# A change to a kernel

A Trainium2 kernel in raw Bass. Each change is traced through the code before it is run; then its result is given, and at the end why.

## The inputs

From the reference program:

~~~python
D_MODEL = 2048
BATCH = 1
SEQ = 256
DEPTH = 1
PLE_DIM = 256
MIX_WIDTH = D_MODEL
HG_KEY = 128
HG_VAL = 128
HG_WIDTH = MIX_WIDTH // 2
HG_HEADS = HG_WIDTH // HG_KEY
ATT_HEAD_DIM = 128
ATT_WIDTH = MIX_WIDTH - HG_WIDTH
ATT_HEADS = ATT_WIDTH // ATT_HEAD_DIM
DILATED_BRANCHES = ((128, 1), (512, 4), (2048, 16))
ATT_BLOCK = 128
CHUNK = 64
D_FF = 5632
CONV_WIDTH = 3
EPS = 1e-6
IN_SIZES = (HG_WIDTH, HG_WIDTH, HG_WIDTH, HG_WIDTH, ATT_WIDTH, ATT_WIDTH, ATT_WIDTH)
IN_COLS = sum(IN_SIZES)
MEM_LEN = 256
HEAD_DIM = 128
N_CONV_GROUPS = 4
CONV_W = N_CONV_GROUPS * HEAD_DIM
CONV_K = 31
N_FOX_HEADS = 8
FOX_W = N_FOX_HEADS * HEAD_DIM
N_MEM_HEADS = 4
MEM_W = N_MEM_HEADS * HEAD_DIM
MIX_W = CONV_W + FOX_W + MEM_W
Q_BLOCK = 128
FORGET_BIAS_INIT = 2.0
D_IN = 3 * CONV_W + 4 * FOX_W + N_FOX_HEADS + 2 * MEM_W
_drawn_inputs = setup_inputs
def setup_inputs(seed=0):
    out = dict(first_inputs(seed))
    for name, value in second_inputs(seed + 1).items():
        if name != "x":
            out[name + "_2"] = value
    return out
def setup_inputs(seed=0):
    import zlib
    import numpy as np
    out = dict(_drawn_inputs(seed))
    spreads = {}
    factors = {'conv_b': 3.489,
     'mem_2': 3.391,
     'norm_g_2': 4.972,
     'mem_norm_g_2': 8.0,
     'b_f_2': 64.0,
     'conv_b_2': 39.043,
     'conv_ln_g_2': 42.152,
     'conv_ln_b_2': 171.871,
     'w_mem_kv_2': 3.228}
    for name, (base, spread) in spreads.items():
        noise = np.random.default_rng([zlib.crc32(name.encode()), seed]).standard_normal(out[name].shape)
        drawn = base * np.exp(spread * noise) if base else spread * noise
        out[name] = __import__('jax').numpy.asarray(drawn.astype(out[name].dtype))
    for name, factor in factors.items():
        out[name] = (out[name] * factor).astype(out[name].dtype)
    return out
~~~

## The kernel

This version passes the check below. Parts that the changes do not touch are left out, as marked.

~~~python
from contextlib import ExitStack
import numpy as np
import concourse.bass as bass
from concourse import mybir
F32 = mybir.dt.float32
F32R = mybir.dt.float32r
BF16 = mybir.dt.bfloat16
U8 = mybir.dt.uint8
ALU = mybir.AluOpType
ACT = mybir.ActivationFunctionType
AX_X = mybir.AxisListType.X
P = 128
T = 256
D = 2048
KT = D // P
HEADS = 8
MEM_HEADS = 4
GROUPS = 4
# ... lines 19 to 23 left out
NS = 4
EPS = 1e-6
SCALE = float(P) ** -0.5
LEVELS = 8
PARTS = 3
FOX_ROWS = 2 * PARTS * HEADS
# ... lines 30 to 33 left out
G_OUT, U_OUT = 60, 60
# ... lines 35 to 38 left out
G_PG, U_PG = 234, 184
# ... lines 40 to 60 left out
    def link(self, ins):
        self.j += 1
        ins.then_inc(self.sem, 1)
        self.eng.wait_ge(self.sem, self.base + self.j)
# ... lines 65 to 70 left out
def build(nc, a, out):
    with ExitStack() as ctx:
        def sem(name):
            return ctx.enter_context(nc.semaphore(name))
# ... lines 75 to 92 left out
        ident = sb("ident", [P, P])
        ones = sb("ones", [P, P])
        bfox = sb("bfox", [FOX_ROWS, 1])
# ... lines 96 to 98 left out
        rstd = sb("rstd", [P, T])
# ... lines 100 to 105 left out
        mult = sb("mult", [P, 3 * P], BF16)
# ... lines 107 to 115 left out
        KB = 1024
# ... lines 117 to 120 left out
        xs_mix = big[:, 0:KT, :]
# ... lines 122 to 168 left out
        xs_h = big[:, 0:KT, :]
        pe_out = over("pe_out", big_at, 32 * KB, [P, KT, T])
        pg_x = over("pg_x", big_at, 48 * KB, [P, 2, T])
# ... lines 172 to 197 left out
        fs = work2("fs", [P, 4 * P])
        fpT = work2("fpT", [P, 4 * P])
        both_rows = work2("both_rows", [2 * FOX_ROWS, FOX_ROWS])
        fo = work2("fo", [P, T])
        zf = work2("zf", [FOX_ROWS, T])
        z1 = work2("z1", [FOX_ROWS, T])
        z2 = work2("z2", [FOX_ROWS, T])
        one8 = work2("one8", [FOX_ROWS, T])
        fox_rows = work2("fox_rows", [FOX_ROWS, 2 * HEADS + 2 + PARTS])
        cc = work2("cc", [FOX_ROWS, T])
        cpos = work2("cpos", [FOX_ROWS, T // 2])[:, :].bitcast(BF16)
        cneg = work2("cneg", [FOX_ROWS, T // 2])[:, :].bitcast(BF16)
        cpart = [work2(f"cpart{n}", [FOX_ROWS, T // 2])[:, :].bitcast(BF16) for n in range(2)]
# ... lines 211 to 217 left out
        ps = ctx.enter_context(nc.psum_tensor("ps", [P, 2, 2 * T], F32))
        ps_lev = ctx.enter_context(nc.psum_tensor("ps_lev", [P, 2, 2, T], F32))
        ps_sc = ctx.enter_context(nc.psum_tensor("ps_sc", [P, 2 * T], F32))
        ps_t = ctx.enter_context(nc.psum_tensor("ps_t", [P, 2 * T], F32))
        bank_a = ctx.enter_context(nc.psum_tensor("bank_a", [P, 2 * T], F32))
        ps_a, ps_cross = bank_a[:, 0:T], bank_a[:, T:T + P]
        bank_b = ctx.enter_context(nc.psum_tensor("bank_b", [P, 2 * T], F32))
# ... lines 225 to 231 stand in the diff
        S = {}
        def s(name):
            if name not in S:
                S[name] = sem(name)
            return S[name]
        once = {name: (kind, n + 1) for kind, names in (
# ... lines 238 to 242 left out
            ("vector_made", ("x_halved", "h1_halved", "wfg_ready", "z_abs", "usq_ready", "cs_ready")),
            ("scalar_made", ("wfg_split", "z_exp", "z_ln", "cl_sig", "h4_last_sq")),
        ) for n, name in enumerate(names)}
        def event(name):
            kind, n = once[name]
            return s(kind), n
# ... lines 249 to 259 left out
        w_hi, w_lo, w_used = sem("w_hi"), sem("w_lo"), sem("w_used")
        part_made, small_ready, out_free = sem("part_made"), sem("small_ready"), sem("out_free")
# ... lines 262 to 265 left out
        def output_made(eng, g, o, last, before):
            eng.wait_ge(*((w_used, g + 1) if o == last else (part_made, before + o + 1)))
# ... lines 268 to 283 left out
        def by_tile(t, first, tile, m, inner=1):
# ... lines 285 to 294 left out
        def _(sp):
            def load(g, source, slot):
                if not (isinstance(g, int) and g < NS):
                    sp.wait_ge(w_used, g - (NS - 1))
# ... lines 299 to 307 left out
            def constant(dst, name, done="consts_in"):
                full = tuple(slice(None) for _ in dst.shape)
                sp.dma_start(dst[full], a[name]).then_inc(s(done), 16)
# ... lines 311 to 338 left out
            sp.wait_ge(w_used, G_DOWN)
# ... lines 340 to 352 left out
        def _(act):
            chain = Chain(act, scalar_step)
            link = chain.link
            def hi(start, i, per, j, cells=KT):
                slot = (start + j) % NS
                act.wait_ge(w_landed[slot], i * (16 * per // NS) + 16 * ((start + j) // NS + 1))
                act.activation(whi[:, slot, 0:cells * P], stage[:, slot, 0:cells * P], ACT.Copy).then_inc(w_hi, 1)
            def evac(u, b, ahead=0, bank=None):
                act.wait_ge(w_used, u + ahead + 1)
                act.wait_ge(out_free, u + 1)
                act.activation(small[:, b, :], (ps[:, b, :] if bank is None else bank)[:, T:2 * T], ACT.Copy).then_inc(small_ready, 1)
            def inverse_root(t, waits, done):
                act.wait_ge(*waits)
                link(act.activation(t, t, ACT.Ln))
                act.activation(t, t, ACT.Exp, scale=-0.5).then_inc(done, 1)
            def ln_ahead():
                act.preload_act_table(ACT.Ln)
            def norm(t, name, sums):
                act.wait_ge(*event(name + "_summed"))
                link(act.activation(t, sums, ACT.Ln, scale=1.0 / D, bias=eps[:, 0:1]))
                act.activation(t, t, ACT.Exp, scale=-0.5).then_inc(event(name + "_norm")[0], 1)
            def split_hi(dst, src, done, scale=1.0):
                act.activation(dst, src, ACT.Copy, scale=scale).then_inc(step(done, 0)[0] if done in steps else s(done), 1)
            for n in range(KT // 2):
                act.dma_start(x_in[:, x_pair(n)], a["x_turned"][:, x_pair(n)]).then_inc(s(x_done(n)), 16)
            act.wait_ge(out_free, FIRST)
# ... lines 379 to 394 left out
            def attention_turned(n):
                wait(act, "p_turned", n + 1)
                act.activation(pT[:, :], ps_t[:, 0:3 * P], ACT.Copy).then_inc(s("pT_ready"), 1)
            def attention_out(n):
                wait(act, "att_out", n + 1)
                act.activation(xs_mix[:, bass.ds(HEADS + n, 1), 0:T], ps_b.unsqueeze(1), ACT.Copy).then_inc(s("att_hi"), 1)
            def recurrence_out(n):
                wait(act, "o_done", 2 * n + 2)
                act.activation(xs_mix[:, bass.ds(n, 1), 0:T], osb[:, :].unsqueeze(1), ACT.Copy).then_inc(s("o_hi"), 1)
            def tanh(e, x, lin, done, i, scale=1.0):
                wait(act, lin, i + 1)
                act.activation(e[:, :], x[:, :], ACT.Tanh, scale=scale).then_inc(s(done), 1)
            def turned(dst, ready, done, i):
                wait(act, ready, i + 1)
                act.activation(dst[:, :, :], ps_t[:, 0:T].rearrange("p (a b) -> p a b", a=2), ACT.Copy).then_inc(s(done), 1)
            def attention_exp(i):
                wait(act, "att_max", i + 1)
                act.activation(sm[:, 0:P], sm[:, 0:P], ACT.Exp, bias=cols[:, 2:3]).then_inc(s("att_exp"), 1)
                act.activation(sm[:, P:3 * P], sm[:, P:3 * P], ACT.Exp, bias=cols[:, 3:4]).then_inc(s("att_exp"), 1)
# ... lines 414 to 469 left out
            def mixers_head(i, before, memory=True, behind=0):
# ... lines 471 to 487 left out
                evac(u + 5, 1 - behind)
# ... lines 489 to 494 left out
                evac(u + 6, behind)
# ... lines 496 to 501 left out
                if memory:
                    evac(u + 7, 1 - behind)
# ... lines 504 to 513 left out
                chain.leave(HEADS - 4)
            mixers_head(HEADS - 2, HEADS - 3, memory=False)
            mixers_head(HEADS - 1, HEADS - 2, memory=False, behind=1)
            attention_turned(HEADS - 1)
# ... lines 518 to 529 stand in the diff
                    hi(G_OUT + 4, i, 4, j + 3)
            norm(rstd[:, :], "mixed", ps_a)
            def split_h1(c):
                act.wait_ge(*step("h1_made", c + 1))
# ... lines 534 to 537 left out
            for c in range(QUARTERS):
                evac(U_FILL + c, c % 2)
# ... lines 540 to 543 left out
            def first_tap(block, b):
                w = [vec[:, bass.ds(V["conv"] + 4 * block + c, 1)] for c in (2, 3)]
                act.wait_ge(s("up_ready"), block + 1)
                act.activation(cy[:, b, :], upb[:, b, 2:T + 2], ACT.Identity, scale=w[0], bias=w[1])\
# ... lines 548 to 551 left out
            def mlp_pairs(i, first=False, last=False):
                for q in range(2):
                    u = U_UP + 4 * i + 2 * q
                    pair = 2 * i + q
                    if first and not q:
                        hi(G_UP, 0, 4, 3)
                        for n, bank in enumerate(wide_banks):
                            act.wait_ge(w_used, u + n + 1)
                            act.wait_ge(out_free, u + n + 1)
                            act.activation(small[:, n, :], bank[:, T:2 * T], ACT.Copy).then_inc(small_ready, 1)
                        evac(u + 2, 0)
# ... lines 563 to 592 left out
            def down_pair(i, last=False):
                for j in range(8):
                    if j % 4 == 3:
                        act.wait_ge(w_used, G_DOWN + 8 * i + j + 1)
                        act.wait_ge(out_free, U_DOWN + 2 * i + j // 4 + 1)
                        act.activation(small[:, j // 4, :], ps[:, j // 4, T:2 * T], ACT.Copy).then_inc(small_ready, 1)
                    if last and j == 7:
                        ln_ahead()
                        act.wait_ge(out_free, U_DOWN + KT + 2)
# ... lines 602 to 610 left out
            def keep(pairs):
                for p in pairs:
                    o = 2 * p + 1
                    output_made(act, G_PE + o // 8, o % 8, 7, o // 8 * 7)
                    act.activation(pe_out[:, 2 * p:2 * p + 2, :], pair_banks[p % len(pair_banks)].rearrange("p (a b) -> p a b", a=2),
                                   ACT.Copy).then_inc(s("pe_kept"), 1)
            def split_h2(n):
                act.wait_ge(*step("h2_made", n + 1))
# ... lines 619 to 633 stand in the diff
                act.activation(act_a[:, bass.ds(k, 1), 0:T], h[:, bass.ds(k, 1), :], ACT.Copy,
                               scale=column("norm_g_2", k)).then_inc(s("xs_n_hi"), 1)
# ... lines 636 to 642 stand in the diff
                    act.activation(pg_s[:, j % 2, :], pg_x[:, j % 2, :], ACT.Sigmoid).then_inc(s("pg_sig"), 1)
                    if j or not first:
                        split_h3(k - 1)
            gate_blocks(0, first=True)
# ... lines 647 to 650 left out
            for n in range(GROUPS):
                u = U_CONV + 2 * n
                evac(u, 0, G_PG - U_PG)
                hi(G_CONV, 0, 0, 2 * n + 3)
                evac(u + 1, 1, G_PG - U_PG)
                if n == 0:
# ... lines 657 to 672 stand in the diff
            def fox_out(n):
                wait(act, "fo_done", n + 1)
                act.activation(xs_y[:, bass.ds(GROUPS + n, 1), 0:T], fo[:, :].unsqueeze(1), ACT.Copy).then_inc(s("fo_hi"), 1)
            def tap_column(tap, k):
                return vec[:, bass.ds(V["taps"] + k * TAPS + tap, 1)]
            def first_taps():
                act.wait_ge(s("u_ready"), GROUPS)
                for k in range(GROUPS):
                    act.activation(uc[:, k, :], upad[:, k, 0:T], ACT.Identity, scale=tap_column(0, k),
                                   bias=column("conv_b_2", k)).then_inc(s("product_made"), 1)
            def tap_products(i, j):
# ... lines 684 to 686 left out
                for k in range(GROUPS):
                    act.activation(made[:, k:k + 1, :], upad[:, k:k + 1, bass.ds(4 * i + j, T)], ACT.Copy,
                                   scale=tap_column(4 * i + j, k)).then_inc(s("product_made"), 1)
            def fox_head(i, before=None):
                u = U_FOX + 4 * i
                evac(u, 0, G_PG - U_PG)
                hi(G_FOX, i, 4, 3)
                if before is None:
# ... lines 695 to 697 left out
                evac(u + 1, 1, G_PG - U_PG)
                hi(G_FOX, i, 4, 4)
                if before is None:
# ... lines 701 to 715 left out
                act.activation(fge[:, :], fgx[:, :], ACT.Tanh, scale=0.5).then_inc(s("fg_tanh"), 1)
# ... lines 717 to 719 left out
                act.activation(fs[:, 0:P], fs[:, 0:P], ACT.Exp, bias=cols[:, 10:11], accum_out=cols[:, 12:13]).then_inc(s("fox_exp"), 1)
                act.activation(fs[:, P:3 * P], fs[:, P:3 * P], ACT.Exp, bias=cols[:, 11:12], accum_out=cols[:, 13:14]).then_inc(s("fox_exp"), 1)
# ... lines 722 to 726 left out
            def memory_turned(n):
                act.wait_ge(s("mp_turned"), n + 1)
                act.activation(fpT[:, :], ps_t[:, :], ACT.Copy).then_inc(s("mpT_ready"), 1)
            def memory_out(n):
                act.wait_ge(s("mo_done"), n + 1)
                act.activation(xs_y[:, GROUPS + HEADS + n, 0:T], fo[:, :], ACT.Copy).then_inc(s("mo_hi"), 1)
            for n in range(MEM_HEADS):
# ... lines 734 to 747 left out
                act.activation(fge[:, :], fgx[:, :], ACT.Tanh, scale=0.5).then_inc(s("mg_tanh"), 1)
                act.wait_ge(s("mv_turned"), n + 1)
                act.activation(fvtok[:, :, :], ps_b.rearrange("p (a b) -> p a b", a=2), ACT.Copy).then_inc(s("mvtok_ready"), 1)
            act.wait_ge(s("cl_ready"), GROUPS)
            act.activation(usq[:, :, :], uc[:, :, :], ACT.Tanh, scale=0.5).then_inc(event("cl_sig")[0], 1)
            for k in range(GROUPS):
# ... lines 754 to 763 left out
                act.activation(usq[:, k, :], sg_c[:, k, :], ACT.Tanh, scale=0.5).then_inc(s("cg_sig"), 1)
# ... lines 765 to 777 left out
            act.wait_ge(w_used, N_BLOCKS)
            act.activation(sq4[:, 1, :], ps[:, 1, 0:T], ACT.Square).then_inc(event("h4_last_sq")[0], 1)
            norm(rstd[:, :], "h4", ps_a)
        @block.vector
        def _(dve):
            chain = Chain(dve, vector_step)
            link = chain.link
            def lo(start, i, per, j, cells=KT):
                dve.wait_ge(w_hi, i * per + (start + j + 1))
                slot = (start + j) % NS
                part = slice(0, cells * P)
                dve.tensor_tensor(wlo[:, slot, part], stage[:, slot, part], whi[:, slot, part].bitcast(F32),
                                  ALU.subtract).then_inc(w_lo, 1)
            def add(u, b, dst=None, bank=None):
                dve.wait_ge(small_ready, u + 1)
                dve.tensor_tensor(tmp[:, b, :] if dst is None else dst, (ps[:, b, :] if bank is None else bank)[:, 0:T], small[:, b, :],
                                  ALU.add).then_inc(out_free, 1)
            def scaled(u, b, dst, done, by=None, factor=None):
                dve.wait_ge(out_free, u + 3)
                by = rstd[:, :] if by is None else by
                if factor is None:
                    dve.tensor_tensor(dst, tmp[:, b, :], by, ALU.mult).then_inc(s(done), 1)
# ... lines 800 to 802 left out
            def queries_scaled(u, b):
                dve.wait_ge(out_free, u + 3)
# ... lines 805 to 811 left out
            dve.memset(dummy[:, :], 0.0).then_inc(out_free, FIRST)
            dve.memset(warm[:, :], 0.0).then_inc(out_free, 2)
# ... lines 814 to 836 left out
            dve.tensor_tensor(wlo[:, 3, :], stage[:, 3, :], whi[:, 3, :].bitcast(F32), ALU.subtract).then_inc(w_lo, FIRST + 1)
            dve.wait_ge(s("consts_in"), 7 * 16)
            middle, half, ex = cols[:, 16:24], cols[:, 24:32], cols[:, 8:16]
# ... lines 840 to 865 left out
            def attention_split(n):
                wait(dve, "att_hi", n + 1)
                dve.tensor_tensor(xs_mix[:, bass.ds(HEADS + n, 1), T:2 * T], ps_b.unsqueeze(1),
                                  xs_mix[:, bass.ds(HEADS + n, 1), 0:T].bitcast(F32), ALU.subtract).then_inc(s("att_split"), 1)
# ... lines 870 to 874 left out
            def recurrence_split(n):
                wait(dve, "o_hi", n + 1)
                dve.tensor_tensor(xs_mix[:, bass.ds(n, 1), T:2 * T], osb[:, :].unsqueeze(1),
                                  xs_mix[:, bass.ds(n, 1), 0:T].bitcast(F32), ALU.subtract).then_inc(s("mix_done"), 1)
            diag = sT[:, :].rearrange("p (c t) -> p c t", c=3)[:, 0:3:2, :]
            def place_levels(i, levels):
                for n in levels:
# ... lines 882 to 886 left out
                    if n == 0:
                        dst, mask, made = diag, *(x.rearrange("p (c t) -> p c t", c=2) for x in (lmask[:, n, :], made))
                    else:
                        m = 2 ** (n - 1)
                        dst, mask = query_half(sT[:, :], m, 2 * P), query_half(lmask[:, n, :], m)
                        made = made[:, 0:P].rearrange("p (c b m) -> p c b m", c=2, m=m)
                    dve.copy_predicated(dst, mask, made).then_inc(s("lev_used"), 1)
# ... lines 894 to 923 left out
            def first_head():
                u = U_MIX
                dve.tensor_tensor(hfx[:, :], first_outputs[0], rstd[:, :], ALU.mult).then_inc(s("hf_lin"), 1)
                dve.scalar_tensor_tensor(out=hqx[:, :], in0=first_outputs[1], scalar=0.5, in1=rstd[:, :],
                                         op0=ALU.mult, op1=ALU.mult).then_inc(s("hq_lin"), 1)
                dve.tensor_tensor(iT[:, :], first_outputs[2], rstd[:, :], ALU.mult).then_inc(s("i_ready"), 1)
# ... lines 930 to 994 left out
            def mixers_head(i, before, memory=True, behind=0):
# ... lines 996 to 1032 left out
                if memory:
                    add(u + 7, 1 - behind, dst=mkv[:, bass.ds(i, 1), :].squeeze(1))
# ... lines 1035 to 1045 left out
            mixers_head(HEADS - 1, HEADS - 2, memory=False, behind=1)
            recurrence_gated(HEADS - 1)
            lo(G_MIX - 3, HEADS - 1, 8, 9)
# ... lines 1049 to 1058 stand in the diff
                    lo(G_OUT + 4, i, 4, j + 3)
            dve.wait_ge(*step("mixed_gain", KT))
            dve.wait_ge(*event("mixed_norm"))
            by_norm = rstd[:, :].unsqueeze(1).to_broadcast([P, KT // QUARTERS, T])
# ... lines 1063 to 1075 left out
            for c, kept in enumerate((0, 1, HEADS - 2, HEADS - 1)):
                if c < QUARTERS - 1:
                    scaled_by_norm(mixed, c + 1)
                add(U_FILL + c, c % 2, dst=mkv[:, kept, :])
# ... lines 1080 to 1104 left out
            def mlp_pairs(i, first=False, last=False):
                for q in range(2):
                    u = U_UP + 4 * i + 2 * q
                    pair = 2 * i + q
                    if first and not q:
                        for n, bank in enumerate(wide_banks):
                            dve.wait_ge(small_ready, u + n + 1)
                            dve.tensor_tensor(first_up[:, n, :], bank[:, 0:T], small[:, n, :], ALU.add).then_inc(out_free, 1)
# ... lines 1113 to 1160 left out
            def split_h2(n):
                part = y_parts[n]
                dve.wait_ge(s("xs_h_hi"), n + 1)
                dve.tensor_tensor(xs_h[:, part, T:2 * T], h[:, part, :],
                                  xs_h[:, part, 0:T].bitcast(F32), ALU.subtract).then_inc(s("xs_h"), 1)
# ... lines 1166 to 1179 left out
            lo(G_PG, 0, 0, 3)
            dve.wait_ge(s("pe_kept"), KT // 2)
# ... lines 1182 to 1188 left out
                dve.scalar_tensor_tensor(out=act_a[:, bass.ds(k, 1), T:2 * T], in0=h[:, bass.ds(k, 1), :],
                                         scalar=column("norm_g_2", k), in1=act_a[:, bass.ds(k, 1), 0:T].bitcast(F32),
                                         op0=ALU.mult, op1=ALU.subtract).then_inc(s("xs_n"), 1)
# ... lines 1192 to 1198 stand in the diff
                    if j or not first:
                        split_h3(k - 1)
            gate_blocks(0, first=True)
# ... lines 1202 to 1204 left out
                chain.leave(3)
            gated(KT - 1, 1)
            split_h3(KT - 1)
# ... lines 1208 to 1221 stand in the diff
                    dve.wait_ge(*event("h3_norm"))
                    scaled(u, 0, cx[:, 0, :], "ca_lin", factor=0.5)
                    scaled(u + 1, 1, cx[:, 1, :], "cv_lin")
# ... lines 1225 to 1233 left out
                    dve.tensor_tensor(wfg_lo, wfg[:, :, :], wfg_hi.bitcast(F32),
                                      ALU.subtract).then_inc(event("wfg_ready")[0], 1)
                dve.wait_ge(s("cv_sig"), n + 1)
# ... lines 1237 to 1248 stand in the diff
                link(dve.tensor_tensor_scan(cc[:, :], one8[:, :], z2[:, :], 0.0, ALU.mult, ALU.add))
                for n, (whole_c, left) in enumerate(((cc, z1), (z1, z2))):
                    link(dve.tensor_copy(cpart[n], whole_c[:, :]))
                    link(dve.tensor_tensor(left[:, :], whole_c[:, :], cpart[n], ALU.subtract))
                keeps = [fox_rows[:, 2 * HEADS + 2 + n:2 * HEADS + 3 + n] for n in range(PARTS)]
                link(dve.tensor_scalar(cc[:, :], z2[:, :], keeps[2], None, ALU.mult))
                for n in range(2):
                    link(dve.scalar_tensor_tensor(out=cc[:, :], in0=cpart[n], scalar=keeps[n], in1=cc[:, :],
                                                  op0=ALU.mult, op1=ALU.add))
# ... lines 1258 to 1261 left out
            def fox_split(n):
                wait(dve, "fo_hi", n + 1)
                dve.tensor_tensor(xs_y[:, bass.ds(GROUPS + n, 1), T:2 * T], fo[:, :].unsqueeze(1),
                                  xs_y[:, bass.ds(GROUPS + n, 1), 0:T].bitcast(F32), ALU.subtract).then_inc(s("fo_split"), 1)
            def fox_head(i, before=None):
                u = U_FOX + 4 * i
                add(u, 0)
# ... lines 1269 to 1276 stand in the diff
                add(u + 1, 1)
                lo(G_FOX, i, 4, 4)
                scaled(u + 1, 1, fkT[:, :], "fk2_ready")
# ... lines 1280 to 1283 left out
                if before is not None:
# ... lines 1285 to 1288 left out
                link(dve.tensor_tensor(fs[:, 0:3 * P], ps_sc[:, 0:3 * P], bias_fox, ALU.add))
                link(dve.tensor_reduce(cols[:, 8:9], fs[:, 0:P], AX_X, ALU.max))
                link(dve.tensor_reduce(cols[:, 9:10], fs[:, P:3 * P], AX_X, ALU.max))
# ... lines 1292 to 1294 left out
                link(dve.reciprocal(cols[:, 14:16], cols[:, 12:14]))
                dve.tensor_scalar(fs[:, 0:P], fs[:, 0:P], cols[:, 14:15], None, ALU.mult).then_inc(s("fp_ready"), 1)
                dve.tensor_scalar(fs[:, P:3 * P], fs[:, P:3 * P], cols[:, 15:16], None, ALU.mult).then_inc(s("fp_ready"), 1)
# ... lines 1298 to 1303 stand in the diff
                fox_head(n + 1, n)
                chain.leave(HEADS - 1)
            uc_mean = ps_lev[:, 0, 0, :]
            uc_square = ps_lev[:, 1, 0, :]
            by_mean = mu[:, :].unsqueeze(1).to_broadcast([P, GROUPS, T])
# ... lines 1309 to 1312 left out
            def memory_split(n):
                dve.wait_ge(s("mo_hi"), n + 1)
                dve.tensor_tensor(xs_y[:, GROUPS + HEADS + n, T:2 * T], fo[:, :],
                                  xs_y[:, GROUPS + HEADS + n, 0:T].bitcast(F32), ALU.subtract).then_inc(s("mo_split"), 1)
            for n in range(MEM_HEADS):
                u = U_MEM + 2 * n
                if n == 3:
                    dve.wait_ge(*event("usq_summed"))
                    dve.tensor_scalar(mu[:, :], uc_square, 1.0 / (GROUPS * P), EPS, ALU.mult, ALU.add).then_inc(event("uc_ms")[0], 1)
# ... lines 1322 to 1376 left out
            def out2(i, j, ahead):
# ... lines 1378 to 1381 left out
                dve.wait_ge(out_free, u + 3)
# ... lines 1383 to 1396 left out
            dve.scalar_tensor_tensor(out=o_out[:, KT - 1, :], in0=ps[:, 1, 0:T], scalar=column("final_g", KT - 1),
                                     in1=rstd[:, :], op0=ALU.mult, op1=ALU.mult).then_inc(s("o_ready"), 1)
        @block.gpsimd
        def _(pool):
# ... lines 1401 to 1442 left out
            squares_and_gain(KT, lambda i: mixed[:, bass.ds(i, 1), :], sq1[:, :].unsqueeze(1),
                             lambda i: pool.wait_ge(out_free, U_OUT + i + 3), "mixed", "ln_mix_post")
            pool.wait_ge(*event("h1_norm"))
            def token_norm(i, first=False):
                for q in range(4):
                    n = 4 * i + q
                    pool.wait_ge(out_free, U_UP + n + 3)
                    wait(pool, "gate_conv" if q % 2 == 0 else "val_conv", 2 * i + q // 2)
                    src = first_up[:, q, :] if first and q < 2 else tmp[:, q % 2, :]
                    pool.tensor_tensor(upb[:, q % 2, 2:T + 2], src, rstd[:, :], ALU.mult).then_inc(s("up_ready"), 1)
# ... lines 1453 to 1472 left out
            squares_and_gain(KT - 1, lambda i: y[:, bass.ds(i, 1), :], sq2[:, :].unsqueeze(1),
                             lambda i: pool.wait_ge(out_free, U_DOWN + i + 3), "y", "ln_ffn_post")
# ... lines 1475 to 1480 left out
            def add_tap(i, j):
                made = (sg_c, usq)[j % 2]
                for half in range(2):
                    pair = slice(2 * half, 2 * half + 2)
                    pool.wait_ge(s("product_made"), i * 16 + 4 * j + 2 * half + 2)
                    if not (isinstance(i, int) and j == 1):
                        pool.wait_ge(s("product_added"), i * 8 + 2 * (j - 1) + half - 1)
# ... lines 1488 to 1503 left out
        def _(pe):
            def product(slot, c, act, bank, start, stop):
                dst = ps[:, bank, :] if isinstance(bank, int) else bank
# ... lines 1507 to 1509 left out
            def cells(slot, bank, xs, order, opens=True, closes=True, ready=None):
                for n, c in enumerate(order):
                    if ready is not None:
                        ready(c)
                    ins = product(slot, c, xs[:, c, :], bank, opens and n == 0, closes and n == len(order) - 1)
                return ins
            def await_block(start, i, per, j, u):
                pe.wait_ge(w_lo, i * per + (start + j + 1))
                pe.wait_ge(out_free, u + 1)
            def whole(start, i, per, j, u, bank, xs, order=tuple(range(KT)), ready=None):
                await_block(start, i, per, j, u)
                cells((start + j) % NS, bank, xs, order, ready=ready).then_inc(w_used, 1)
            def column_sums(dst, srcs, waits, done):
# ... lines 1523 to 1530 left out
            def masked_scores(q, k, terms):
                for t, (c0, c1) in enumerate(((0, P), (P, 3 * P))):
                    rows, n = slice(t * P, t * P + P), c1 - c0
# ... lines 1534 to 1551 left out
            def levels(i, which):
                for n in which:
# ... lines 1554 to 1561 left out
                    else:
                        dst = ps_lev[:, n // 2 % 2, n % 2, 0:P] if n < LEVELS else ps_cross
# ... lines 1564 to 1575 left out
            def attention_scores(i):
# ... lines 1577 to 1579 left out
                masked_scores(aqT, akT, lambda rows, n: ()).then_inc(s("sc_ready"), 1)
# ... lines 1581 to 1589 left out
            def last_block(start, i, u, b):
                await_block(start, i, 8, 6, u + 6)
                cells((start + 6) % NS, b, act_a, range(3 * KT // 4), closes=False)
                levels(i, range(4, LEVELS + 1))
                cells((start + 6) % NS, b, act_a, range(3 * KT // 4, KT), opens=False).then_inc(w_used, 1)
            def first_head():
                u = U_MIX
                pe.wait_ge(out_free, FIRST + 2)
                for n in range(WARM):
                    pe.matmul(ps_sc[:, :], warm[:, 0:P], warm[:, :], start=True, stop=True)
                for c in range(QUARTERS):
                    for g, dst in enumerate(first_outputs[:2]):
# ... lines 1602 to 1606 left out
                        if c == QUARTERS - 1:
                            ins.then_inc(w_used, 1)
# ... lines 1609 to 1611 left out
                ins.then_inc(w_used, 1)
                pe.wait_ge(s("xs_x"), QUARTERS)
                await_block(G_MIX, 0, 8, 3, u + 3)
# ... lines 1615 to 1617 left out
                cells(3, 1, act_a, range(KT // 4, KT), opens=False).then_inc(w_used, 1)
# ... lines 1619 to 1643 left out
            def mixers_head(i, before, memory=True, behind=0):
                start, u = G_MIX - 2 - behind, U_MIX + i * 8 - 2 - behind
                whole(start, i, 8, 0, u, behind, act_a)
                recurrence_weighted(before)
                attention_turned(before)
                whole(start, i, 8, 1, u + 1, 1 - behind, act_a)
                whole(start, i, 8, 2, u + 2, behind, act_a)
                whole(start, i, 8, 3, u + 3, 1 - behind, act_a)
                whole(start, i, 8, 4, u + 4, behind, act_a)
# ... lines 1653 to 1656 left out
                whole(start, i, 8, 5, u + 5, 1 - behind, act_a)
                attention_scores(i)
                if memory:
                    whole(start, i, 8, 6, u + 6, behind, act_a)
# ... lines 1661 to 1664 left out
                if memory:
                    pe.wait_ge(s("xs_mem"), KT)
                    whole(start, i, 8, 7, u + 7, 1 - behind, xs_mem)
# ... lines 1668 to 1671 left out
            with pe.Fori(0, HEADS - 4) as n:
                mixers_head(n + 2, n + 1)
            mixers_head(HEADS - 2, HEADS - 3, memory=False)
# ... lines 1675 to 1690 stand in the diff
            cells((G_OUT + 2) % NS, out_banks[2], xs_mix, known[:4], closes=False)
            pe.wait_ge(s("att_split"), HEADS)
            pe.wait_ge(s("mix_done"), HEADS)
            for j in range(2):
                cells((G_OUT + j) % NS, out_banks[j], xs_mix, late, opens=False).then_inc(w_used, 1)
            cells((G_OUT + 2) % NS, out_banks[2], xs_mix, (*known[4:], *late), opens=False).then_inc(w_used, 1)
            whole(G_OUT, 0, 0, 3, U_OUT + 3, out_banks[3], xs_mix)
            with pe.Fori(0, 3) as i:
                for j in range(4):
                    whole(G_OUT + 4, i, 4, j, U_OUT + 4 + 4 * i + j, j % 2, xs_mix)
            await_block(G_FILL, 0, 0, 0, U_FILL)
            cells(G_FILL % NS, 0, xs_mem, range(KT // 2), closes=False)
            column_sums(ps_a, [acc[:, :]], lambda n: step("mixed_acc", KT), "mixed_summed")
            cells(G_FILL % NS, 0, xs_mem, range(KT // 2, KT), opens=False).then_inc(w_used, 1)
            for j in range(1, 4):
                whole(G_FILL, 0, 0, j, U_FILL + j, j % 2, xs_mem)
            for part in (slice(0, KT // 2), quarter(2), quarter(3)):
                for j, bank in enumerate(wide_banks):
                    if part.start == 0:
                        pe.wait_ge(w_lo, G_UP + j + 1)
                    ins = cells((G_UP + j) % NS, bank, act_a, range(KT)[part], opens=part.start == 0, closes=part.stop == KT,
                                ready=None if j else lambda c: pe.wait_ge(s("xs_u"), c + 1))
                    if part.stop == KT:
                        ins.then_inc(w_used, 1)
            pe.wait_ge(w_lo, G_UP + 3)
            pe.wait_ge(out_free, U_UP + 1)
            cells((G_UP + 2) % NS, 0, act_a, range(KT)).then_inc(w_used, 1)
            pe.wait_ge(w_lo, G_UP + 4)
            pe.wait_ge(out_free, U_UP + 2)
            cells((G_UP + 3) % NS, 1, act_a, range(KT // 4), closes=False)
            column_sums(ps_b, [acc[:, :]], lambda n: event("h1_halved"), "h1_summed")
            cells((G_UP + 3) % NS, 1, act_a, range(KT // 4, KT), opens=False).then_inc(w_used, 1)
# ... lines 1723 to 1726 left out
            with pe.Fori(0, KT // 2) as i:
                for j in range(8):
                    part, bank = j % 4, j // 4
                    pe.wait_ge(w_lo, G_DOWN + 8 * i + j + 1)
                    if part == 0:
                        pe.wait_ge(out_free, U_DOWN + 2 * i + bank + 1)
                    if j < 4:
                        pe.wait_ge(s("xs_g"), DOWN_CELLS * (part + 1))
                    for c in range(DOWN_CELLS):
                        k = DOWN_CELLS * part + c
                        ins = product((G_DOWN + j) % NS, c, big[:, k, :], bank, k == 0, k == FT - 1)
                    ins.then_inc(w_used, 1)
            def pair_place(o):
                bank = pair_banks[o // 2 % len(pair_banks)]
                return bank[:, o % 2 * T:(o % 2 + 1) * T]
            def parts(g, outs, last, per, xs, pairs_from=None):
                pe.wait_ge(w_lo, g + 1)
                for o in outs:
                    if pairs_from is None:
                        place = whole_outputs[o]
                    else:
                        pair = (pairs_from + o) // 2
                        if pair >= len(pair_banks):
                            pe.wait_ge(s("pe_kept"), pair - len(pair_banks) + 1)
                        if pair >= len(pair_banks) - 2:
                            pe.wait_ge(out_free, U_PG + 2)
# ... lines 1753 to 1759 left out
                    ins.then_inc(w_used if o == last else part_made, 1)
            pe.wait_ge(s("xs_p"), 2)
            parts(G_PE, range(4), 7, 2, xs_p, 0)
            column_sums(ps_a, [acc[:, :], y_sq[:, :]], lambda n: step("y_acc", KT - 1 + n), "y_summed")
# ... lines 1764 to 1779 stand in the diff
                                keep_clock(3)
                            pe.wait_ge(s("xs_h"), c // 4 + 1 if c < KT // 2 else c // 2 - 1)
                        ins = product((G_PG + j) % NS, c, xs_h[:, c, :], gate_banks[j], opens and c == 0, c == KT - 1)
                    if opens and not j:
                        keep_clock(3)
# ... lines 1785 to 1791 stand in the diff
            late = KT - 2
            for j in range(2):
                await_block(G_CONV, 0, 0, j, U_CONV + j)
                cells((G_CONV + j) % NS, j, act_a, range(late), closes=False,
                      ready=None if j else lambda c: pe.wait_ge(s("xs_n"), c + 1))
            for j in range(2):
                cells((G_CONV + j) % NS, j, act_a, range(late, KT), opens=False,
                      ready=None if j else lambda c: pe.wait_ge(s("xs_n"), c + 1)).then_inc(w_used, 1)
            column_sums(ps_b, [acc[:, :]], lambda n: step("h3_acc", KT), "h3_summed")
            for j in range(2, 2 * GROUPS):
                whole(G_CONV, 0, 0, j, U_CONV + j, j % 2, act_a)
                if j == 2 * GROUPS - 3:
                    pe.wait_ge(*event("wfg_ready"))
# ... lines 1805 to 1812 stand in the diff
                    turn(ps_t[:, c * P:(c + 1) * P], fs[:, c * P:(c + 1) * P], "fp_turned", c == 2)
            def fox_out(n):
                wait(pe, "fvtok_ready", n + 1)
                wait(pe, "fpT_ready", n + 1)
                weighted(ps_a, fvtok, fpT).then_inc(s("fo_ready"), 1)
            def fox_head(i, before=None):
                u = U_FOX + 4 * i
                whole(G_FOX, i, 4, 0, u, 0, act_a)
                whole(G_FOX, i, 4, 1, u + 1, 1, act_a)
                if before is not None:
                    fox_turned(before)
                whole(G_FOX, i, 4, 2, u + 2, 0, act_a)
                whole(G_FOX, i, 4, 3, u + 3, 1, act_a)
                if before is not None:
# ... lines 1827 to 1831 left out
                masked_scores(fqT, fkT, lambda rows, n: ((cpos[:, rows], cneg[:, 0:n]),))\
# ... lines 1833 to 1839 left out
            def memory_turned(n):
                pe.wait_ge(s("mp_ready"), 2 * n + 2)
                for t in range(2):
                    for m in range(2):
                        turn(ps_t[:, m * T + t * P:m * T + t * P + P], fs[:, t * T + m * P:t * T + m * P + P],
# ... lines 1845 to 1852 left out
            for n in range(MEM_HEADS):
# ... lines 1854 to 1858 left out
                else:
                    await_block(G_MEM, 0, 0, 1, u + 1)
                    cells((G_MEM + 1) % NS, 1, act_a, range(KT // 2), closes=False)
                    fox_turned(HEADS - 1)
                    cells((G_MEM + 1) % NS, 1, act_a, range(KT // 2, KT), opens=False).then_inc(w_used, 1)
# ... lines 1864 to 1885 left out
            with pe.Fori(0, 3) as i:
                for j in range(4):
                    whole(G_OUT2, i, 4, j, U_OUT2 + 4 * i + j, j % 2, xs_y, order,
                          ready=None if j else lambda c: c == 0 and pe.wait_ge(s("xs_yc"), GROUPS))
            for j in range(3):
                whole(G_OUT2, 3, 4, j, U_OUT2 + 12 + j, j % 2, xs_y, order)
            await_block(G_OUT2, 3, 4, 3, U_OUT2 + 15)
# ... lines 1893 to 1900 left out
            ins.then_inc(w_used, 1)
            column_sums(ps_a, [acc[:, :], sq4[:, 1, :]],
                        lambda n: event("h4_last_sq") if n else step("h4_acc", KT - 1), "h4_summed")
def kernel(**inputs):
# ... lines 1905 to 1916 left out
    hq, hf, hi, hg, aq, ak, av = (blocks(w) for w in np.split(w_in, 7, axis=1))
# ... lines 1918 to 1935 left out
    bfox = np.tile(get["b_f_2"].reshape(HEADS), 2 * PARTS).reshape(FOX_ROWS, 1)
# ... lines 1937 to 1967 left out
        "ident": np.eye(P, dtype=f32), "ones": np.ones((P, P), f32), "mult": tiles(count[:, turned]).astype(b16),
# ... lines 1969 to 1981 left out
~~~

## The check

Each version is built for the chip and then run in the instruction-level simulator with its race detector on. The run must end, and the outputs must be finite and agree with the reference within bounds. A version can fail by a data race, a semaphore race, a deadlock, NaN or inf, wrong values, a read of memory that it has not written, or a refusal by the build. The simulator fills memory that was never written with NaN and refuses most reads of bytes that still belong to an earlier tile.

## Change 1, to the kernel above

~~~diff
--- before.py
+++ after.py
@@ -225,7 +225,7 @@
         ps_b = bank_b[:, 0:T]
         wide_banks = [ps_lev[:, b, :, :].rearrange("p a b -> p (a b)") for b in range(2)]
         first_outputs = [ps_lev[:, 0, 0, :], ps_lev[:, 1, 0, :], ps_b]
-        gate_banks = [ps[:, 0, :], ps[:, 1, :], wide_banks[1]]
+        gate_banks = [wide_banks[1], ps[:, 0, :], ps[:, 1, :], wide_banks[1]]
         out_banks = [ps[:, 0, :], ps[:, 1, :], wide_banks[0], ps[:, 1, :]]
         whole_outputs = [ps_lev[:, 0, 0, :], ps_lev[:, 1, 0, :], ps_sc[:, 0:T], ps_t[:, 0:T]]
         pair_banks = [*wide_banks, ps_sc[:, :], ps_t[:, :], bank_b[:, :], ps[:, 0, :], ps[:, 1, :]]
@@ -518,12 +518,14 @@
             inverse_root(var[:, :], (s("var_ready"), HEADS), s("o_norm"))
             attention_out(HEADS - 1)
             recurrence_out(HEADS - 1)
+            hi(G_OUT, 0, 0, 3)
             ln_ahead()
             for j in range(4):
                 act.wait_ge(w_used, U_OUT + j + 1)
                 act.wait_ge(out_free, U_OUT + j + 1)
                 act.activation(small[:, j % 2, :], out_banks[j][:, T:2 * T], ACT.Copy).then_inc(small_ready, 1)
-                hi(G_OUT, 0, 0, j + 3)
+                if j:
+                    hi(G_OUT, 0, 0, j + 3)
             with act.Fori(0, 3) as i:
                 for j in range(4):
                     evac(U_OUT + 4 + 4 * i + j, j % 2)
@@ -619,15 +621,15 @@
                 act.activation(xs_h[:, y_parts[n], 0:T], h[:, y_parts[n], :], ACT.Copy).then_inc(s("xs_h_hi"), 1)
             norm(rstd[:, :], "y", ps_a)
             hi(G_PE, 0, 0, 3)
-            keep(range(2))
             split_h2(0)
-            keep(range(2, 7))
+            keep(range(5))
             split_h2(1)
+            keep(range(5, 7))
             hi(G_PE, 0, 0, 4)
             keep(range(7, 8))
+            hi(G_PG, 0, 0, 3)
             for n in range(2, len(y_parts)):
                 split_h2(n)
-            hi(G_PG, 0, 0, 3)
             act.activation(dummy[:, 0:1], rstd[:, 0:1], ACT.Sigmoid)
             def split_h3(k):
                 act.wait_ge(s("h3_ready"), k + 1)
@@ -636,7 +638,7 @@
             def gate_blocks(i, first=False):
                 for j in range(4):
                     k = 4 * i + j
-                    evac(U_PG + k, j % 2, G_PG - U_PG, gate_banks[j] if first and j < 3 else None)
+                    evac(U_PG + k, j % 2, G_PG - U_PG, gate_banks[j] if first else None)
                     if j or not first:
                         hi(G_PG, i, 4, j + 3)
                     act.wait_ge(out_free, U_PG + k + 3)
@@ -657,16 +659,17 @@
                     norm(rstd[:, :], "h3", ps_b)
                 else:
                     hi(G_CONV, 0, 0, 2 * n + 4)
+                if n == GROUPS - 1:
+                    act.wait_ge(*event("z_abs"))
+                    act.activation(z1[:, :], z1[:, :], ACT.Exp, scale=-1.0).then_inc(event("z_exp")[0], 1)
+                    act.wait_ge(*event("z_exp"))
+                    act.activation(z1[:, :], z1[:, :], ACT.Ln, bias=1.0).then_inc(event("z_ln")[0], 1)
                 act.wait_ge(s("cv_lin"), n + 1)
                 act.activation(ce[:, :], cx[:, 1, :], ACT.Tanh, scale=0.5).then_inc(s("cv_sig"), 1)
                 if n == 0:
                     hi(G_CONV, 0, 0, 4)
                     act.wait_ge(s("fox_in"), 3 * 16)
                     act.activation(wfg_hi, wfg[:, :, :], ACT.Copy).then_inc(event("wfg_split")[0], 1)
-            act.wait_ge(*event("z_abs"))
-            act.activation(z1[:, :], z1[:, :], ACT.Exp, scale=-1.0).then_inc(event("z_exp")[0], 1)
-            act.wait_ge(*event("z_exp"))
-            act.activation(z1[:, :], z1[:, :], ACT.Ln, bias=1.0).then_inc(event("z_ln")[0], 1)
             def fox_turned(n):
                 wait(act, "fp_turned", n + 1)
                 act.activation(fpT[:, 0:3 * P], ps_t[:, 0:3 * P], ACT.Copy).then_inc(s("fpT_ready"), 1)
@@ -1049,10 +1052,12 @@
             attention_split(HEADS - 1)
             recurrence_normed(HEADS - 1)
             recurrence_split(HEADS - 1)
+            lo(G_OUT, 0, 0, 3)
             for j in range(4):
                 dve.wait_ge(small_ready, U_OUT + j + 1)
                 dve.tensor_tensor(mixed[:, j, :], out_banks[j][:, 0:T], small[:, j % 2, :], ALU.add).then_inc(out_free, 1)
-                lo(G_OUT, 0, 0, j + 3)
+                if j:
+                    lo(G_OUT, 0, 0, j + 3)
             with dve.Fori(0, 3) as i:
                 for j in range(4):
                     add(U_OUT + 4 + 4 * i + j, j % 2, dst=mixed[:, bass.ds(4 + 4 * i + j, 1), :].squeeze(1))
@@ -1192,7 +1197,7 @@
             def gate_blocks(i, first=False):
                 for j in range(4):
                     k = 4 * i + j
-                    add(U_PG + k, j % 2, dst=pg_x[:, j % 2, :], bank=gate_banks[j] if first and j < 3 else None)
+                    add(U_PG + k, j % 2, dst=pg_x[:, j % 2, :], bank=gate_banks[j] if first else None)
                     if j or not first:
                         gated(k - 1, (j - 1) % 2)
                         lo(G_PG, i, 4, j + 3)
@@ -1208,14 +1213,23 @@
             link(dve.memset(upad[:, :, :], 0.0))
             link(dve.memset(one8[:, :], 1.0))
             rows = slice(0, 2 * FOX_ROWS)
+            def logits_added():
+                dve.wait_ge(s("fl_parts"), 1)
+                link(dve.tensor_tensor(both_rows[:, :], ident[rows, 0:FOX_ROWS], ident[rows, FOX_ROWS:2 * FOX_ROWS], ALU.add))
+                link(dve.tensor_copy(fs[rows, T:2 * T], ps_t[rows, T:2 * T]))
+                dve.tensor_tensor(fs[rows, 0:T], ps_t[rows, 0:T], fs[rows, T:2 * T], ALU.add).then_inc(s("fl_added"), 1)
+            def logits_bent():
+                dve.wait_ge(s("fl_ready"), 1)
+                link(dve.tensor_tensor(zf[:, :], ps_t[0:FOX_ROWS, 0:T], rstd[0:FOX_ROWS, :], ALU.mult))
+                link(dve.tensor_scalar(zf[:, :], zf[:, :], bfox[:, 0:1], None, ALU.add))
+                link(dve.tensor_scalar(z1[:, :], zf[:, :], -1.0, None, ALU.mult))
+                dve.tensor_tensor(z1[:, :], zf[:, :], z1[:, :], ALU.max).then_inc(event("z_abs")[0], 1)
+                link(dve.tensor_scalar(zf[:, :], zf[:, :], 0.0, None, ALU.min))
             for n in range(GROUPS):
                 u = U_CONV + 2 * n
                 add(u, 0)
                 if n == GROUPS - 1:
-                    dve.wait_ge(s("fl_parts"), 1)
-                    link(dve.tensor_tensor(both_rows[:, :], ident[rows, 0:FOX_ROWS], ident[rows, FOX_ROWS:2 * FOX_ROWS], ALU.add))
-                    link(dve.tensor_copy(fs[rows, T:2 * T], ps_t[rows, T:2 * T]))
-                    dve.tensor_tensor(fs[rows, 0:T], ps_t[rows, 0:T], fs[rows, T:2 * T], ALU.add).then_inc(s("fl_added"), 1)
+                    logits_bent()
                 if n == 0:
                     lo(G_CONV, 0, 0, 3)
                     add(u + 1, 1)
@@ -1237,12 +1251,8 @@
                 dve.wait_ge(s("ca_lin"), n + 1)
                 dve.scalar_tensor_tensor(out=upad[:, n, TAPS - 1:], in0=ce[:, :], scalar=1.0, in1=cx[:, 0, :],
                                          op0=ALU.add, op1=ALU.mult).then_inc(s("u_ready"), 1)
-            dve.wait_ge(s("fl_ready"), 1)
-            link(dve.tensor_tensor(zf[:, :], ps_t[0:FOX_ROWS, 0:T], rstd[0:FOX_ROWS, :], ALU.mult))
-            link(dve.tensor_scalar(zf[:, :], zf[:, :], bfox[:, 0:1], None, ALU.add))
-            link(dve.tensor_scalar(z1[:, :], zf[:, :], -1.0, None, ALU.mult))
-            dve.tensor_tensor(z1[:, :], zf[:, :], z1[:, :], ALU.max).then_inc(event("z_abs")[0], 1)
-            link(dve.tensor_scalar(zf[:, :], zf[:, :], 0.0, None, ALU.min))
+                if n == GROUPS - 2:
+                    logits_added()
             def forget_gate():
                 dve.wait_ge(*event("z_ln"))
                 link(dve.tensor_tensor(z2[:, :], zf[:, :], z1[:, :], ALU.subtract))
@@ -1269,8 +1279,6 @@
                 lo(G_FOX, i, 4, 3)
                 wait(dve, "fsc_ready", i)
                 scaled(u, 0, fqT[:, :], "fq_ready", factor=SCALE)
-                if before is None:
-                    forget_gate()
                 for n, t in enumerate((cpos, cneg)):
                     dve.tensor_scalar(t, cc[:, :], fox_rows[:, bass.ds(i + n * HEADS, 1)],
                                       fox_rows[:, 2 * HEADS + n:2 * HEADS + n + 1], ALU.mult, ALU.add).then_inc(s("c_ready"), 1)
@@ -1298,6 +1306,7 @@
                 if before is not None:
                     fox_split(before)
                 twice_gated(fge[:, :], fgx[:, :], "fg_tanh", i + 1)
+            forget_gate()
             fox_head(0)
             with dve.Fori(0, HEADS - 1) as n:
                 chain.enter(n, 5)
@@ -1675,16 +1684,17 @@
             mixers_head(HEADS - 1, HEADS - 2, memory=False, behind=1)
             late = (HEADS - 1, 2 * HEADS - 1)
             known = [c for c in range(KT) if c not in (*late, HEADS - 2)] + [HEADS - 2]
-            half = len(known) // 2
+            first, half = 3, 9
             pe.wait_ge(s("mix_done"), HEADS - 2)
             pe.wait_ge(s("att_split"), HEADS - 1)
             await_block(G_OUT, 0, 0, 0, U_OUT)
             cells(G_OUT % NS, 0, xs_mix, known, closes=False,
                   ready=lambda c: c == HEADS - 2 and pe.wait_ge(s("mix_done"), HEADS - 1))
+            await_block(G_OUT, 0, 0, 1, U_OUT + 1)
+            cells((G_OUT + 1) % NS, 1, xs_mix, known[:first], closes=False)
             recurrence_summed(HEADS - 1)
             attention_turned(HEADS - 1)
-            await_block(G_OUT, 0, 0, 1, U_OUT + 1)
-            cells((G_OUT + 1) % NS, 1, xs_mix, known[:half], closes=False)
+            cells((G_OUT + 1) % NS, 1, xs_mix, known[first:half], opens=False, closes=False)
             attention_out(HEADS - 1)
             cells((G_OUT + 1) % NS, 1, xs_mix, known[half:], opens=False, closes=False)
             pe.wait_ge(w_lo, G_OUT + 3)
@@ -1764,16 +1774,15 @@
             parts(G_PE, range(4, 8), 7, 2, xs_p, 0)
             parts(G_PE + 1, range(8), 7, 2, xs_p, 8)
             def keep_clock(n):
+                pe.wait_ge(s("pe_kept"), 3)
                 for _ in range(n):
                     pe.matmul(ps_sc[:, 0:P], ones[:, :], ident[:, :], start=True, stop=True)
             for part in (slice(0, KT // 2), *y_parts[2:]):
                 opens = part.start == 0
                 for j in range(3 if opens else 2):
-                    if opens and j < 2:
-                        pe.wait_ge(s("pe_kept"), len(pair_banks) - 1 + j)
-                        await_block(G_PG, 0, 0, j, U_PG + j)
-                    if j == 2:
-                        pe.wait_ge(w_lo, G_PG + 3)
+                    if opens:
+                        pe.wait_ge(s("pe_kept"), (2, len(pair_banks) - 1, len(pair_banks))[j])
+                        pe.wait_ge(w_lo, G_PG + j + 1)
                     for c in range(KT)[part]:
                         if not j:
                             if c == KT // 4:
@@ -1785,7 +1794,9 @@
                     if part.stop == KT:
                         ins.then_inc(w_used, 1)
             cells((G_PG + 2) % NS, gate_banks[2], xs_h, range(KT // 2, KT), opens=False).then_inc(w_used, 1)
-            whole(G_PG, 0, 0, 3, U_PG + 3, 1, xs_h)
+            pe.wait_ge(w_lo, G_PG + 4)
+            pe.wait_ge(out_free, U_PG + 3)
+            cells((G_PG + 3) % NS, gate_banks[3], xs_h, range(KT)).then_inc(w_used, 1)
             with pe.Fori(0, 3) as i:
                 for j in range(4):
                     whole(G_PG + 4, i, 4, j, U_PG + 4 + 4 * i + j, j % 2, xs_h)
@@ -1805,8 +1816,9 @@
                     for k in range(KT):
                         ins = pe.matmul(ps_t[0:2 * FOX_ROWS, :], wfg_parts[:, k, :], act_a[:, k, :], start=k == 0, stop=k == KT - 1)
                     ins.then_inc(s("fl_parts"), 1)
-            pe.wait_ge(s("fl_added"), 1)
-            pe.matmul(ps_t[0:FOX_ROWS, 0:T], both_rows[:, :], fs[0:2 * FOX_ROWS, 0:T], start=True, stop=True).then_inc(s("fl_ready"), 1)
+                if j == 2 * GROUPS - 2:
+                    pe.wait_ge(s("fl_added"), 1)
+                    pe.matmul(ps_t[0:FOX_ROWS, 0:T], both_rows[:, :], fs[0:2 * FOX_ROWS, 0:T], start=True, stop=True).then_inc(s("fl_ready"), 1)
             def fox_turned(n):
                 wait(pe, "fp_ready", 2 * n + 2)
                 for c in range(3):
~~~

### Trace

1. Hunks in the diff's order.
- `gate_banks`: now four entries, gate outputs 0 and 3 in `wide_banks[1]`, 1 and 2 in `ps` banks 0 and 1.
- Scalar queue, output stage: `hi(G_OUT, 0, 0, 3)` moves before the loop; trips j=1..3 keep theirs.
- Scalar queue, PE stage: `split_h2(0)` moves before `keep(range(5))`, `split_h2(1)` before `keep(range(5, 7))`, and `hi(G_PG, 0, 0, 3)` before the later splits.
- Scalar `gate_blocks`: all four first trips take `gate_banks[j]`.
- Scalar, conv loop: the z1 Exp and Ln move into trip n=3.
- Vector: `lo(G_OUT, 0, 0, 3)` moves ahead; `add` takes `gate_banks[j]`.
- Vector: `logits_added` at the end of n=2, `logits_bent` in n=3, `forget_gate` before `fox_head(0)`.
- Tensor, output stage: three cells of block G_OUT+1 go before `recurrence_summed`; `half` becomes 9.
- Tensor, gates: `keep_clock` waits for `pe_kept` 3; the opening waits change; gate 3 goes to `gate_banks[3]`.
- Tensor: the `fl_ready` matmul moves to just after j=6.

2. What a value of `out_free` means. Vector seeds it with FIRST and 2, and `add` gives 1 per unit. `await_block` waits for u+1 with alternating banks, so bank reuse needs unit u-2 drained: u-1 adds plus 2 is u+1. Hence `out_free >= U_PG+3` means unit U_PG+0 is drained.

3. Is gate output 0 written over a pair still held in `wide_banks[1]`? `pair_banks` is [wide0, wide1, ps_sc, ps_t, bank_b, ps0, ps1]. Pair 1 is in wide1, pair 5 in ps0, pair 6 in ps1, pair 7 back in wide0. The waits are `(2, len(pair_banks) - 1, len(pair_banks))[j]`, that is 2, 6 and 7, and Scalar keeps pairs in order 0 to 7. Value 2 means pair 1 is copied, 6 pair 5, 7 pair 6. Pair 7 may still be read, but in wide0, another bank. The dropped `out_free` waits asked for U_PG+1 and U_PG+2; `parts` already made the tensor queue wait for `out_free, U_PG + 2` at pair 5. All covered.

4. Gate output 3 into wide1: `pe.wait_ge(out_free, U_PG + 3)` means unit U_PG+0, wide1's reader, has finished. Scalar's evac precedes that add through `small_ready`. In the loop after it, U_PG+4 in bank 0 waits for U_PG+5, units through +2 drained, and bank 0 was unit +1. U_PG+5 in bank 1 waits for units through +3; bank 1 was unit +2. Readers match: evac and add both take `gate_banks[j] if first`, and later trips use `ps[:, j % 2]`. Order of `w_used` stays 0, 1, 2, 3.

5. `keep_clock` writes `ps_sc`, which held pair 2. The old opening wait of 6 covered it; the new one is 2. The added `pe.wait_ge(s("pe_kept"), 3)` closes that gap.

6. Can the Scalar reorder deadlock? Pair 7 needs `pe_kept` 1, and that now stands behind `split_h2(0)`, which waits for `h2_made` 1. That needs the norm of y, which Scalar issues earlier; the tensor queue issues `y_summed` before pair 2. The vector queue waits for all `pe_kept` only after `lo(G_PG, 0, 0, 3)`, in an unchanged order, and both early splits still precede `hi(G_PE, 0, 0, 4)` as before. Block G_PG+3 = 237 lands after `w_used` 234, meaning block 233, the second PE block; `keep(range(7, 8))` already waits for that block. The tensor gate loop reaches c=7 needing `xs_h` 2, hence `split_h2(1)`, which stands behind pairs 0 to 4, all issued earlier. The steps making `h2_made` are left out, but nothing printed joins them to `pe_kept`. `xs_h` occupies 16×512×4 bytes = 32 KB of `big`, and `pe_out` begins at 32 KB, so the interleaving shares no bytes.

7. Output stage. Block G_OUT+3 = 63 loads after `w_used` 60, so block 59 is consumed and slot 3 of stage, whi and wlo is free. Conversion order stays 63, 64, 65, 66 on both queues, and block 64 is still converted after trip j=1's wait on `w_used`.

8. Does the earlier `await_block(G_OUT, 0, 0, 1, U_OUT + 1)` wait for something that needs `recurrence_summed(7)`? It needs w_lo 62 and out_free 62, meaning block 61 split and unit 59 added. Scalar's conversions run in sequence, and `hi(63)` is the first after `attention_turned(7)`, so 61 lies in `mixers_head(7)` or before. Vector names block 62 in `lo(G_MIX - 3, HEADS - 1, 8, 9)` right after `recurrence_gated(7)`, so lo(61) and add of unit 59 lie in or before `mixers_head(7)`. They stand ahead of the gating that leads to the sum, so no cycle appears. Unit 59 was in bank 1 (behind=1, j=6), and 62 covers it.

9. Cells: `known` has 14 entries, 0..5, 8..14, 6. Slices [:3], [3:9], [9:] cover each once, with opens only in the first; late cells 7 and 15 close. Cell 6 comes last, after block 60's wait for `mix_done` 7. The bodies of `recurrence_summed` and `attention_turned` are left out, but they already ran between whole blocks alternating `ps` banks, and the turned product is read from `ps_t`. The open sum in ps bank 1 is not printed as their target.

10. Logits. `fl_parts` follows tensor block j=5. Vector at n=2 has added units 4 and 5, then `logits_added` waits for `fl_parts`. The tensor queue runs j=6 (out_free through unit 4), then waits for `fl_added`. Vector's n=2 needs `cv_sig` 3, from Scalar after evac 5 and block 8's conversion, whose load needs only block 4 used. None of this needs j=6. At n=3, vector adds unit 6 and waits for `fl_ready`, which precedes j=7 on the tensor queue. No loop of waits.

11. Scalar n=3 does evac 7, converts block 10, then waits for `z_abs`; vector issues that before any wait for `cv_sig` 4. `scalar_made` still counts wfg_split 1, z_exp 2, z_ln 3, and `vector_made` still has wfg_ready 3 before z_abs 4, because tensor waits for wfg_ready at j=5. `ps_t` is read only after `fl_parts` or `fl_ready`, and rewritten only after `fl_added`.

12. Does `forget_gate` lose a wait by moving? It keeps `dve.wait_ge(*event("z_ln"))`; `zf` was completed by a link; `fox_rows` is behind `fox_in` through `wfg_split`. Its last stt writing `cc` is linked before `c_ready` work. Link counts run straight up to `chain.enter(n, 5)`, and the loop's body is unchanged since the moved call was only for `before is None`.

13. Weighing: no fault found. The riskiest new access is gate output 0 in `wide_banks[1]`, closed by `pe_kept` 2, with gate 3 there closed by `out_free` U_PG+3. What remains is the left-out code on the vector queue. The forecast is a pass.

Verdict before the run: it passes the check (chance of passing: 88 in 100).

### Result

The version passed the check. It also gave the right result on a Trainium2 chip.

## Why change 1 passed

A near version failed with a data race:

~~~text
PsumBankConflict: PSUM bank conflict (core 0): PE WRITE(ps_sc) and the earlier Activation READ(ps_sc) both use PSUM bank 4, partitions 0-31, and nothing orders them: the earlier instruction is Activation instruction #772 and engine PE is only synchronized with Activation instructions through #771.
Prior Instruction I-1476 : ACT Activation wait:S[part_made]>=6 out=[dt.float32@pe_out_110_set+1024:[[4096, 128], [1, 512]]] in=[dt.float32@ps_sc_set:[[512, 128], [1, 512]], 0, 1, 0] func=ActivationFunctionType.Copy  update:S[pe_kept]++1
[cut]
~~~

From that version to this one:

~~~diff
--- before.py
+++ after.py
@@ -1775,4 +1775,5 @@
             parts(G_PE + 1, range(8), 7, 2, xs_p, 8)
             def keep_clock(n):
+                pe.wait_ge(s("pe_kept"), 3)
                 for _ in range(n):
                     pe.matmul(ps_sc[:, 0:P], ones[:, :], ident[:, :], start=True, stop=True)
~~~

The easiest place to break was `keep_clock`, whose matmuls write `ps_sc[:, 0:P]`, the bank that also serves `pair_banks` as pair 2. The old opening wait asked `pe_kept` for `len(pair_banks) - 1 + j`, so 6 at j=0, which covered pair 2's copy. The change lowers the j=0 wait to 2, the value needed for gate output 0 in `wide_banks[1]` (pair 1). Two copies prove pairs 0 and 1 gone, not pair 2.

The added `pe.wait_ge(s("pe_kept"), 3)` supplies the missing order.

The near version differs only by that line. Its message names a PE write of `ps_sc` against the Scalar copy that waits for `part_made` 6 and writes `pe_out` at offset 1024. That is pair 2: `o` = 5 gives 0 + 5 + 1 = 6, and slot 4 × 256 = 1024. PE was synchronized through #771, likely pair 1's copy; pair 2's is #772.

The rule comes from the message, and the Trainium skill's PSUM page agrees: two engines on one bank and quadrant must be ordered. No chip run of the near version is given (not run).

The trace in hindsight. The forecast was right. Step 5 decided it: it found that the old 6 became 2 while `ps_sc` held pair 2, and that the added wait for 3 closes it. Step 13 ranked `wide_banks[1]` as riskiest, but the near run broke at `ps_sc`. Steps 6, 8, 9 and 12 lean on left-out lines (what makes `h2_made`, the add of unit 59, the bodies of `recurrence_summed` and `attention_turned`, the link counts). The passing run settles the deadlock doubts of 6, 8 and 10 and the bank doubt of 9 in the simulator; one right chip run agrees.

To carry over. When a change lowers a semaphore wait because one bank needs only the smaller count, check every later write on that queue that relied on the larger count, filler matmuls into another shared bank included.
